# A change to a kernel

A Trainium2 kernel in raw Bass. Each change is traced through the code before it is run; then its result is given, and at the end why.

## The inputs

From the reference program:

~~~python
D_MODEL = 1024
BATCH = 1
SEQ = 512
DEPTH = 1
DEC_BATCH = 8
DEC_SEQ = 16
PAST_LEN = 512
CHUNK = 64
Q_BLOCK = 128
MIX_WIDTH = D_MODEL
SB_HEADS = 8
SB_HEAD_DIM = MIX_WIDTH // 2 // SB_HEADS
SB_WIDTH = SB_HEADS * SB_HEAD_DIM
MLA_HEADS = 8
MLA_NOPE_DIM = 64
MLA_ROPE_DIM = 32
MLA_V_DIM = (MIX_WIDTH - SB_WIDTH) // MLA_HEADS
MLA_WIDTH = MLA_HEADS * MLA_V_DIM
MLA_Q_RANK = 384
MLA_KV_RANK = 256
MLA_QK_DIM = MLA_NOPE_DIM + MLA_ROPE_DIM
MLA_SCALE = MLA_QK_DIM ** -0.5
ROPE_BASE = 10000.0
IN_SPLITS = (SB_WIDTH, 2 * SB_WIDTH, 3 * SB_WIDTH,
             3 * SB_WIDTH + MLA_Q_RANK, 3 * SB_WIDTH + MLA_Q_RANK + MLA_KV_RANK)
IN_WIDTH = 3 * SB_WIDTH + MLA_Q_RANK + MLA_KV_RANK + MLA_ROPE_DIM
PEER_HEADS = 8
PEER_N_KEYS = 128
PEER_N_EXPERTS = PEER_N_KEYS * PEER_N_KEYS
PEER_KEY_DIM = 256
PEER_HALF = PEER_KEY_DIM // 2
PEER_TOPK = 16
PEER_TOKEN_BLOCK = 256
ADA_SCALE = 0.5
NORM_EPS = 1e-6
kernel_name = 'sb_mla_peer_streaming_encoder_step'
def setup_inputs(seed: int = 0) -> dict:
    key = jax.random.key(seed)
    ks = iter(jax.random.split(key, 40))
    f32 = jnp.float32
    def nrm(shape, scale):
        return jax.random.normal(next(ks), shape, f32) * scale
    def gain(shape):
        return 1.0 + 0.02 * jax.random.normal(next(ks), shape, f32)
    L, D = DEPTH, D_MODEL
    return {
        'x_prompt': nrm((BATCH, SEQ, D), 1.0),
        'x_sample': nrm((DEC_BATCH, DEC_SEQ, D), 1.0),
        'c_prompt': nrm((BATCH, D), 1.0),
        'c_sample': nrm((DEC_BATCH, D), 1.0),
        'cache_sb_k': nrm((L, DEC_BATCH, PAST_LEN, SB_HEADS, SB_HEAD_DIM), 1.0),
        'cache_sb_v': nrm((L, DEC_BATCH, PAST_LEN, SB_HEADS, SB_HEAD_DIM), 1.0),
        'cache_mla_ckv': nrm((L, DEC_BATCH, PAST_LEN, MLA_KV_RANK), 1.0),
        'cache_mla_krope': nrm((L, DEC_BATCH, PAST_LEN, MLA_ROPE_DIM), 1.0),
        'w_ada': nrm((L, D, 6 * D), ADA_SCALE * D ** -0.5),
        'b_ada': nrm((L, 6 * D), 0.01),
        'g_mix_pre': gain((L, D)),
        'g_mix_post': gain((L, D)),
        'g_ffn_pre': gain((L, D)),
        'g_ffn_post': gain((L, D)),
        'w_in': nrm((L, D, IN_WIDTH), D ** -0.5),
        'g_q_lat': gain((L, MLA_Q_RANK)),
        'g_kv_lat': gain((L, MLA_KV_RANK)),
        'w_uq': nrm((L, MLA_Q_RANK, MLA_HEADS * MLA_QK_DIM), MLA_Q_RANK ** -0.5),
        'w_uk': nrm((L, MLA_KV_RANK, MLA_HEADS, MLA_NOPE_DIM), MLA_KV_RANK ** -0.5),
        'w_uv': nrm((L, MLA_KV_RANK, MLA_HEADS, MLA_V_DIM), MLA_KV_RANK ** -0.5),
        'g_sb_out': gain((L, SB_WIDTH)),
        'g_mla_out': gain((L, MLA_WIDTH)),
        'w_out': nrm((L, MIX_WIDTH, D), MIX_WIDTH ** -0.5),
        'w_peer_q': nrm((L, D, PEER_HEADS * PEER_KEY_DIM), D ** -0.5),
        'sub_keys_1': nrm((L, PEER_N_KEYS, PEER_HALF), PEER_HALF ** -0.5),
        'sub_keys_2': nrm((L, PEER_N_KEYS, PEER_HALF), PEER_HALF ** -0.5),
        'u_experts': nrm((L, PEER_N_EXPERTS, D), D ** -0.5),
        'v_experts': nrm((L, PEER_N_EXPERTS, D), 1.0),
    }
def setup_inputs(seed=0):
    import zlib
    import numpy as np
    out = dict(_drawn_inputs(seed))
    spreads = {}
    factors = {'g_ffn_post': 8.0, 'g_q_lat': 2.751}
    for name, (base, spread) in spreads.items():
        noise = np.random.default_rng([zlib.crc32(name.encode()), seed]).standard_normal(out[name].shape)
        drawn = base * np.exp(spread * noise) if base else spread * noise
        out[name] = jnp.asarray(drawn.astype(out[name].dtype))
    for name, factor in factors.items():
        out[name] = (out[name] * factor).astype(out[name].dtype)
    return out
~~~

## The kernel

This version passes the check below. Parts that the changes do not touch are left out, as marked.

~~~python
import math
from contextlib import ExitStack
import numpy as np
import concourse.bass as bass
from concourse import mybir
F32 = mybir.dt.float32
U32 = mybir.dt.uint32
BF16 = mybir.dt.bfloat16
F32R = mybir.dt.float32r
ALU = mybir.AluOpType
ACT = mybir.ActivationFunctionType
AX_X = mybir.AxisListType.X
P = 128
D = 1024
KD = D // P
SEQ = 512
NSEQ = 8
STEP = 16
PAST = 512
KEYS = PAST + STEP
N = SEQ + NSEQ * STEP
# ... lines 22 to 30 left out
SBW = H * HD
QR = 384
KVR = 256
# ... lines 34 to 47 left out
WIDE = 96
# ... lines 49 to 97 left out
    def wait(self, n=None):
        self.eng.wait_ge(self.sem, self.n if n is None else n)
def build(nc, A):
# ... lines 101 to 114 left out
    with ctx:
        PS = ctx.enter_context(nc.psum_tensor("PS", [P, 8, 512], F32))
        const = sb("const", 0, [P, NCONST])
        C = {k: const[:, a:a + n] for k, (a, n) in CCOL.items()}
        ident = C["ident"]
# ... lines 120 to 133 left out
def phase_condition_and_project(nc, A, env):
    sb, sem, PS, ident = (env[k] for k in ("sb", "sem", "PS", "ident"))
# ... lines 136 to 151 left out
    kT = sb("kT", 36, [P, SBW // P, N])
# ... lines 153 to 162 left out
    ada_psum, ada_ready = sem("ada_psum"), sem("ada_ready")
    x_sq, x_rstd, x_sqrt, xn_ready = sem("x_sq"), sem("x_rstd"), sem("x_sqrt"), sem("xn_ready")
    xT_psum, hT_ready, v_step = sem("xT_psum"), sem("hT_ready"), sem("v_step")
    q_psum, q_ready = sem("q_psum"), sem("q_ready")
# ... lines 167 to 180 left out
    with nc.Block() as block:
# ... lines 182 to 218 left out
        def _(act):
# ... lines 220 to 252 left out
            def upper_columns(g, i=0):
# ... lines 254 to 256 left out
                elif i == 0:
                    act.wait_ge(ada_psum, 1)
# ... lines 259 to 289 left out
        def _(pe):
            pe.wait_ge(const_in, 16)
            pe.wait_ge(vec_in, 16 * len(VECTORS))
            pe.transpose(PS[:, 1, 0:NV], vrow[:], ident[0:NV, 0:NV]).then_inc(small_T, 1)
            pe.wait_ge(c_in, 32)
            pe.transpose(PS[:, 0, 0:NC_ * KD], crow[:], ident[0:NC_ * KD, 0:NC_ * KD]).then_inc(small_T, 1)
# ... lines 296 to 303 left out
            mm.then_inc(ada_psum, 1)
# ... lines 305 to 353 left out
            for c in range(SBW // P):
                for b in range(2):
                    i = 2 * c + b
                    if i >= 2:
                        pe.wait_ge(q_ready, i - 1)
# ... lines 359 to 365 left out
        def _(dve):
# ... lines 367 to 377 left out
            dve.tensor_scalar(stat[:, 1, 0:NT], stat[:, 0, 0:NT], 1.0 / D, EPS, ALU.mult, ALU.add).then_inc(x_rstd, 1)
            dve.wait_ge(x_sqrt, 1)
            dve.reciprocal(stat[:, 2, 0:NT], stat[:, 1, 0:NT]).then_inc(x_rstd, 1)
            dve.wait_ge(ada_psum, 1)
            dve.wait_ge(small_ready, 1)
            m = 2 * KD
            dve.tensor_tensor(adaT[:, 0:m, :], PS[:, 2, 0:m * NC_].rearrange("p (m c) -> p m c", c=NC_),
                              vecT[:, VROW["b_ada"]:VROW["b_ada"] + m].unsqueeze(2).broadcast_to((P, m, NC_)), ALU.add).then_inc(ada_ready, 1)
            dve.wait_ge(ada_ready, 1)
            dve.tensor_scalar(coef[:, 0], adaT[:, SC1:SC1 + KD, :], 1.0, None, ALU.add).then_inc(ada_ready, 1)
            dve.wait_ge(ada_ready, 2)
            g = VROW["g_mix_pre"]
            dve.tensor_tensor(coef[:, 0], coef[:, 0], vecT[:, g:g + KD].unsqueeze(2).broadcast_to((P, KD, NC_)), ALU.mult).then_inc(ada_ready, 1)
            dve.wait_ge(ada_ready, 3)
# ... lines 392 to 422 left out
            for c in range(SBW // P):
                for b in range(2):
                    dve.wait_ge(q_psum, 2 * c + b + 1)
                    dve.tensor_scalar(qT[:, c, b * HALF:(b + 1) * HALF], PS[:, 6 + b, 0:HALF], SB_SCALE, None, ALU.mult).then_inc(q_ready, 1)
def modulate(dve, step, out, psum, scale, shift, t, b, done):
# ... lines 428 to 438 left out
    dve.tensor_tensor(dst, dst, h, ALU.add).then_inc(done, 1)
def phase_latents(nc, A, env):
    sb, sem, PS, C, ident = (env[k] for k in ("sb", "sem", "PS", "C", "ident"))
    vecT, stat, lat, junk, qT = (env[k] for k in ("vecT", "stat", "lat", "junk", "qT"))
    CQ, CK = QR // P, KVR // P
# ... lines 444 to 455 left out
    qz = [sb(f"qz{j}", 46 + 8 * j, [P, SBW // P, SEQ]) for j in range(2)]
# ... lines 457 to 486 left out
    with nc.Block() as block:
        @block.sync
        def _(sp):
            sp.dma_start(wuq[:], A["w_uq"][0].rearrange("(c p) m -> p c m", p=P)).then_inc(wuq_in, 16)
            sp.dma_start(gkv[:], A["g_kv_lat"].broadcast_to((P, KVR))).then_inc(gkv_in, 16)
# ... lines 492 to 501 left out
        def _(pool):
            pool.memset(krpad[:, :, 0:HD], 0.0).then_inc(pad_zero, 1)
            for j in range(2):
                pool.memset(qz[j][:], 0.0).then_inc(qz_ready, 1)
            pool.wait_ge(qz_ready, 2)
            for j in range(2):
# ... lines 508 to 510 left out
                pool.tensor_copy(qz[j][own], qT[own, :, 0:SEQ]).then_inc(qz_ready, 1)
        @block.scalar
        def _(act):
# ... lines 514 to 523 left out
            def latent_columns(t):
# ... lines 525 to 528 left out
                if t < PT:
                    act.activation(kmT[HD:QK, :, t * P:(t + 1) * P], src.unsqueeze(1).broadcast_to((ROPE, H, P)), ACT.Copy).then_inc(kr_evac, 1)
# ... lines 531 to 546 left out
        def _(pe):
            def latents(t):
# ... lines 549 to 561 left out
                pe.transpose(PS[0:QK, 1, KVR:KVR + P], krpad[:, t, :], ident).then_inc(cl_psum, 1)
# ... lines 563 to 615 left out
        def _(dve):
            step = Step(dve, l_step)
            dve.wait_ge(l_sq, 2 * NT)
            dve.tensor_scalar(stat[:, 3, 0:NT], stat[:, 3, 0:NT], 1.0 / QR, EPS, ALU.mult, ALU.add).then_inc(l_var, 1)
            dve.tensor_scalar(stat[:, 4, 0:NT], stat[:, 4, 0:NT], 1.0 / KVR, EPS, ALU.mult, ALU.add).then_inc(l_var, 1)
# ... lines 621 to 638 left out
            def latent_columns(t):
                dve.wait_ge(ql_psum, t + 1)
                dve.tensor_tensor(qlatT[:, :, t * P:(t + 1) * P], PS[:, 0, 0:QR].rearrange("p (c n) -> p c n", c=CQ),
                                  vecT[:, g:g + CQ].unsqueeze(2).broadcast_to((P, CQ, P)), ALU.mult).then_inc(ql_ready, 1)
            latent_columns(0)
            for t in range(NT):
# ... lines 645 to 660 left out
                step(dve.tensor_tensor(b, w, z, ALU.add))
# ... lines 662 to 668 left out
def phase_prompt_attention(nc, A, env):
    sb, sem, PS, C, ident = (env[k] for k in ("sb", "sem", "PS", "C", "ident"))
    stat, qz, kT, vt, qmT, kmT, vm = (env[k] for k in ("stat", "qz", "kT", "vt", "qmT", "kmT", "vm"))
    osT = sb("osT", 135, [P, SBW // P, N])
    omT = sb("omT", 145, [P, SBW // P, N])
    env["env"].update(osT=osT, omT=omT)
    t1 = sb("t1", 189, [P, 2, SEQ])
    t2 = sb("t2", 193, [P, 2, SEQ])
    pr = sb("pr", 197, [P, 2, SEQ])
    aT = sb("aT", 10, [P, 2, PT, P])
    pT = sb("pT", 14, [P, 2, PT, P])
    peak, total, inverse = stat[:, 3, 0:2], stat[:, 4, 0:2], stat[:, 5, 0:2]
    wada = [sb(f"wada_b{i}", (66, 123.5)[i], [P, KD, 2 * P]) for i in range(2)]
    wada_in = [sem(f"pa_wada_in{i}") for i in range(2)]
# ... lines 683 to 689 stand in the diff
    R = len(ROUNDS)
    assert 2 * R == NREST
    def W(r):
        return (ROUNDS[r][0] + 1) * P
    with nc.Block() as block:
        @block.sync
        def _(sp):
            for r in range(R):
                if r >= 2:
                    sp.wait_ge(S["ada_psum"], r - 1)
                c0 = (2 * KD + 2 * r) * P
# ... lines 701 to 711 stand in the diff
                w = W(r)
                act.wait_ge(S["z_psum"], r + 1)
                if r:
                    act.wait_ge(S["tail"], 2 * r)
                act.activation(t1[:, :, 0:w], PS[:, 0:2, 0:w], ACT.Abs).then_inc(S["z_abs"], 1)
                act.wait_ge(S["z_abs"], r + 1)
                act.activation(t1[:, :, 0:w], t1[:, :, 0:w], ACT.Exp, scale=-1.0).then_inc(S["soft1"], 1)
                act.wait_ge(S["soft1"], r + 1)
                act.activation(t1[:, :, 0:w], t1[:, :, 0:w], ACT.Ln, bias=1.0).then_inc(S["soft2"], 1)
            def softmax(r):
                w = W(r)
                act.wait_ge(S["s_bias"], r + 1)
                if r:
                    act.wait_ge(S["mT_psum"], r)
                for j in range(2):
                    act.activation(pr[:, j, 0:w], PS[:, 2 + j, 0:w], ACT.Exp, bias=peak[:, j:j + 1], scale=MLA_SCALE,
                                   accum_out=total[:, j:j + 1]).then_inc(S["p_exp"], 1)
            def transposed(r, dst, psum, done, used):
                i = ROUNDS[r][0]
                act.wait_ge(S[psum], r + 1)
                if r:
                    act.wait_ge(S[used], r)
                act.activation(dst[:, 0, 0:i + 1, :], PS[:, 4, 0:W(r)].rearrange("p (k n) -> p k n", n=P), ACT.Copy).then_inc(S[done], 1)
            act.preload_act_table_set("natural_log_exp_and_others")
            softmax(0)
# ... lines 737 to 743 stand in the diff
                    softplus(r + 1)
                act.wait_ge(S["om_psum"], r + 1)
                act.activation(omT[:, hp, i * P:(i + 1) * P], PS[:, 7, 0:P], ACT.Copy).then_inc(S["om_out"], 1)
                transposed(r, aT, "aT_psum", "aT0", "os_psum")
                if r + 1 < R:
                    transposed(r + 1, pT, "mT_psum", "mT0", "om_psum")
        @block.tensor
        def _(pe):
            def sb_scores(r):
                i, hp = ROUNDS[r]
# ... lines 754 to 760 stand in the diff
                if r:
                    pe.wait_ge(S["p_exp"], 2 * r)
                for j in range(2):
                    h = 2 * hp + j
                    pe.matmul(PS[:, 2 + j, 0:W(r)], qmT[:, h, i * P:(i + 1) * P], kmT[:, h, 0:W(r)], start=True, stop=False)
                    mm = pe.matmul(PS[:, 2 + j, i * P:(i + 1) * P], C["chunk_row"][0:QK, :], C["chunk_col"][0:QK, :], start=False, stop=True)
                mm.then_inc(S["s_psum"], 1)
            def transposes(r, src, need, count, free, done):
                for j in range(2):
                    pe.wait_ge(S[need], count)
# ... lines 771 to 773 left out
                    for k in range(ROUNDS[r][0] + 1):
                        mm = pe.transpose(PS[:, 4 + j, k * P:(k + 1) * P], src[:, j, k * P:(k + 1) * P], ident)
                mm.then_inc(S[done], 1)
            def values(r, v, wT, need, free, bank, done):
                i, hp = ROUNDS[r]
                for n in need:
                    pe.wait_ge(S[n], r + 1)
                if r:
                    pe.wait_ge(S[free], r)
                for j in range(2):
                    h = 2 * hp + j
                    for k in range(i + 1):
                        mm = pe.matmul(PS[j * HD:(j + 1) * HD, bank, 0:P], v[:, k, h * HD:(h + 1) * HD], wT[:, j, k, :],
                                       start=k == 0, stop=k == i)
# ... lines 788 to 793 stand in the diff
                        mm = pe.matmul(PS[:, 6, P + m * NC_:P + (m + COPIES) * NC_], wada[r % 2][:, k, j * P:(j + 1) * P],
                                       cT[:, k, :].unsqueeze(1).broadcast_to((P, COPIES, NC_)), start=k == 0, stop=k == KD - 1)
                mm.then_inc(S["ada_psum"], 1)
            sb_scores(0)
            mla_scores(0)
            for r in range(R):
                transposes(r, pr, "p_ready", 2 * (r + 1), (("aT0", r), ("aT1", r)), "mT_psum")
                if r + 1 < R:
                    mla_scores(r + 1)
                values(r, vm, pT, ("mT0", "mT1"), "om_out", 7, "om_psum")
                if r + 1 < R:
                    sb_scores(r + 1)
                conditioning(r)
                transposes(r, t2, "a_ready", r + 1, (("mT0", r + 1), ("mT1", r + 1)), "aT_psum")
                values(r, vt, aT, ("aT0", "aT1"), "os_out", 6, "os_psum")
        @block.vector
        def _(dve):
            def start(r):
                w = W(r)
                dve.wait_ge(S["s_psum"], r + 1)
                if r:
                    dve.wait_ge(S["p_ready"], 2 * r)
                dve.tensor_reduce(peak, PS[:, 2:4, 0:w], AX_X, ALU.max).then_inc(S["s_peak"], 1)
                dve.wait_ge(S["s_peak"], r + 1)
                dve.tensor_scalar(peak, peak, -MLA_SCALE, None, ALU.mult).then_inc(S["s_bias"], 1)
            def transposed(r, dst, psum, done, used):
                i = ROUNDS[r][0]
# ... lines 821 to 823 left out
                dve.tensor_copy(dst[:, 1, 0:i + 1, :], PS[:, 5, 0:W(r)].rearrange("p (k n) -> p k n", n=P)).then_inc(S[done], 1)
            def weights(r):
                w = W(r)
                start(r)
                dve.wait_ge(S["p_exp"], 2 * (r + 1))
                dve.reciprocal(inverse, total).then_inc(S["p_inv"], 1)
                dve.wait_ge(S["p_inv"], r + 1)
                for j in range(2):
                    dve.tensor_scalar(pr[:, j, 0:w], pr[:, j, 0:w], inverse[:, j:j + 1], None, ALU.mult).then_inc(S["p_ready"], 1)
# ... lines 833 to 842 stand in the diff
                for j in range(2):
                    rev = (lambda b: b[:, j, last::-1])
                    dve.tensor_tensor_scan(rev(t2), C["ones"][:, 0:1].broadcast_to((P, w)), rev(t1), 0.0, ALU.mult, ALU.add).then_inc(S["tail"], 1)
# ... lines 846 to 856 stand in the diff
            dve.wait_ge(S["ada_ready"], 1)
            dve.tensor_scalar(coef[:, 1], adaT[:, SC2:SC2 + KD, :], 1.0, None, ALU.add).then_inc(S["coef_step"], 1)
            dve.wait_ge(S["coef_step"], 1)
            g = VROW["g_ffn_pre"]
            dve.tensor_tensor(coef[:, 1], coef[:, 1], vecT[:, g:g + KD].unsqueeze(2).broadcast_to((P, KD, NC_)), ALU.mult
                              ).then_inc(S["coef_step"], 1)
def phase_sample_attention(nc, A, env):
    sb, sem, PS, C, ident = (env[k] for k in ("sb", "sem", "PS", "C", "ident"))
    stat, qT, kT, qmT, ckvT, krT, qabsT, osT, omT = (env[k] for k in ("stat", "qT", "kT", "qmT", "ckvT", "krT", "qabsT", "osT", "omT"))
    KBLK, CQ, CK = PAST // P, SBW // P, KVR // P
    flat = PS[:].rearrange("p b n -> p (b n)")
    z, s = flat[:, 0:KEYS], flat[:, 1024:1024 + KEYS]
    s_new = flat[:, 1024 + PAST:1024 + PAST + WIDE]
# ... lines 870 to 875 left out
    keyT = sb("keyT", 10, [P, CQ, PAST])
    latT = sb("latT", 66, [P, CK, PAST])
    rotT = sb("rotT", 70, [QK, PAST])
    qblk = sb("qblk", 72, [P, CQ, P])
    qabs = sb("qabs", 120.5, [P, CK, P])
    qrot = sb("qrot", 121.5, [QK, P])
    olatT = sb("olatT", 123.5, [P, CK, H, P])
    t1, t2, pr = sb("st1", 189, [P, KEYS]), sb("st2", 191.25, [P, KEYS]), sb("spr", 193.5, [P, KEYS])
# ... lines 884 to 890 stand in the diff
    turn = [S["turn0"], S["turn1"]]
    KV, OWN = CQ + CK + 1, 4
    PER = OWN + KV
    def new_cols(b, step=STEP):
        return bass.ds(SEQ + b * step, step)
    def wide(cols):
        return cols.unsqueeze(1).broadcast_to((cols.shape[0], WIDE // STEP, STEP))
    def loop(eng, body):
        with eng.Fori(0, NSEQ // 2 - 1) as pair:
            body(pair, 0, True, True)
            body(pair, 1, True, True)
        body(NSEQ // 2 - 1, 0, True, False)
        body(NSEQ // 2 - 1, 1, False, False)
    def place(e, n, caches):
        return 2 * KV + (PER if caches else OWN) * e + n
    def piece(pair, e, n, caches):
        return pair * (2 * PER) + place(e, n, caches)
    def parity(e, n, caches):
        return place(e, n, caches) % 2
    def before(pair, e, n, caches):
        return pair * PER + (place(e, n, caches) // 2 + 1)
    def weight_target(n, e):
        bank, dst = 4 + e, (pT, aT)[n // 2]
# ... lines 914 to 917 left out
        bank = 4 + e
# ... lines 919 to 928 left out
    def evacuate(eng, copy, mine, pair, e, ns, caches):
        for n in ns:
            if parity(e, n, caches) == mine:
                eng.wait_ge(S["turned"], piece(pair, e, n, caches) + 1)
                copy(*(weight_target(n, mine) if n < OWN else cache_target(n - OWN, mine))).then_inc(turn[mine], 1)
    with nc.Block() as block:
        @block.sync
        def _(sp):
# ... lines 937 to 945 left out
            sp.wait_ge(S["zeroed"], 6)
# ... lines 947 to 951 left out
            with sp.Fori(1, NSEQ // 2) as it:
                for e in range(2):
# ... lines 954 to 957 left out
                    sp.wait_ge(S["os_psum"], it * 2 + (e - 1))
                    load_values(it * 2 + e, e)
        @block.gpsimd
        def _(pool):
            for i in range(2):
                pool.memset(vnew[i][:], 0.0).then_inc(S["zeroed"], 1)
                pool.memset(cnew[i][:], 0.0).then_inc(S["zeroed"], 1)
                pool.memset(kr[i][:, :, 0:HD], 0.0).then_inc(S["zeroed"], 1)
# ... lines 966 to 979 stand in the diff
                return act.activation(dst, src, ACT.Copy)
            act.preload_act_table_set("natural_log_exp_and_others")
            act.sem_inc(turn[0], 1)
            act.sem_inc(S["ol_out"], 1)
            act.wait_ge(S["zeroed"], 9)
            evacuate_first(act, copy, 0, 0)
            def softplus(b):
                act.wait_ge(S["z_psum"], b + 1)
                act.activation(t1[:], z, ACT.Abs).then_inc(S["z_abs"], 1)
                act.wait_ge(S["z_abs"], b + 1)
                act.activation(t1[:], t1[:], ACT.Exp, scale=-1.0).then_inc(S["soft1"], 1)
                act.wait_ge(S["soft1"], b + 1)
                act.activation(t1[:], t1[:], ACT.Ln, bias=1.0).then_inc(S["soft2"], 1)
            def softmax(b):
# ... lines 994 to 1000 stand in the diff
                evacuate(act, copy, 0, pair, e, (0, 1), caches)
                act.wait_ge(S["ol_psum"], b + 1)
                act.activation(olatT[:, :, :, bass.ds(b * STEP, STEP)],
                               PS[:, 7, 0:CK * P].rearrange("p (c h q) -> p c h q", c=CK, h=H), ACT.Copy).then_inc(S["ol_out"], 1)
                if more:
                    softplus(b + 1)
                evacuate(act, copy, 0, pair, e, (2, 3), caches)
                if more:
                    softmax(b + 1)
                if caches:
                    evacuate(act, copy, 0, pair, e, range(OWN, OWN + KV - 3), caches)
                if more:
                    stick(b + 1)
                if caches:
                    evacuate(act, copy, 0, pair, e, range(OWN + KV - 3, PER), caches)
# ... lines 1016 to 1019 left out
            loop(act, body)
        @block.tensor
        def _(pe):
            def turn_piece(out, ins, bank, before):
                pe.wait_ge(turn[bank], before)
                for k, (o, i, idn) in enumerate(zip(out, ins, [ident] * len(ins))):
                    mm = pe.transpose(o, i, idn)
                mm.then_inc(S["turned"], 1)
            def cache_pieces(e, count, ns, bank_of, before):
                for n in ns:
                    bank = bank_of(n)
                    if n < CQ:
                        src, arrived, rows, width = kc[e], "kc_in", P, slice(n * P, (n + 1) * P)
                    elif n < CQ + CK:
                        src, arrived, rows, width = cc[e], "cc_in", P, slice((n - CQ) * P, (n - CQ + 1) * P)
                    else:
                        src, arrived, rows, width = kr[e], "kr_in", QK, slice(0, QK)
                    pe.wait_ge(IN[arrived][e], count)
                    turn_piece([PS[0:rows, 4 + bank, k * P:(k + 1) * P] for k in range(KBLK)],
                               [src[:, k, width] for k in range(KBLK)], bank, before(n))
            cache_pieces(0, 16, range(KV), lambda n: n % 2, lambda n: n // 2 + 1)
            pe.wait_ge(turn[0], (KV + 1) // 2 + 1)
            pe.wait_ge(turn[1], KV // 2 + 1)
            def scores(b):
                pe.wait_ge(S["qblk_ready"], b + 1)
# ... lines 1045 to 1051 stand in the diff
                    pe.matmul(s[:, 0:PAST], qabs[:, c, :], latT[:, c, :], start=c == 0, stop=False)
                pe.matmul(s[:, 0:PAST], qrot[:], rotT[:], start=False, stop=True)
                for c in range(CK):
                    pe.matmul(s_new, qabs[:, c, :], wide(ckvT[:, c, new_cols(b)]), start=c == 0, stop=False)
                pe.matmul(s_new, qrot[:], wide(krT[:, bass.ds(b * STEP, STEP)]), start=False, stop=True).then_inc(S["s_psum"], 1)
            scores(0)
            cache_pieces(1, 16, range(KV), lambda n: (KV + n) % 2, lambda n: (KV + n) // 2 + 1)
            def body(pair, e, more, caches):
                b = pair * 2 + e
                for w, (src, need) in enumerate(((pr, "p_ready"), (t2, "a_ready"))):
                    if w and more:
                        pe.wait_ge(S["logit"], b + 1)
                        scores(b + 1)
                    pe.wait_ge(S[need], b + 1)
                    n = 2 * w
                    bank = parity(e, n, caches)
                    turn_piece([PS[:, 4 + bank, k * P:(k + 1) * P] for k in range(KBLK)],
                               [src[:, k * P:(k + 1) * P] for k in range(KBLK)], bank, before(pair, e, n, caches))
                    turn_piece([PS[0:STEP, 5 - bank, 0:P]], [src[:, PAST:KEYS]], 1 - bank, before(pair, e, n + 1, caches))
                    pe.wait_ge(turn[bank], before(pair, e, n, caches) + 1)
                    pe.wait_ge(turn[1 - bank], before(pair, e, n + 1, caches) + 1)
                    if w == 0:
                        pe.wait_ge(IN["new_in"][e], pair * 32 + 32)
                        pe.wait_ge(S["ol_out"], b + 1)
                        for c in range(CK):
                            for k in range(KBLK + 1):
                                v = cc[e][:, k, c * P:(c + 1) * P] if k < KBLK else cnew[e][:, c * P:(c + 1) * P]
                                mm = pe.matmul(PS[:, 7, c * P:(c + 1) * P], v, pT[:, k, :], start=k == 0, stop=k == KBLK)
                        mm.then_inc(S["ol_psum"], 1)
                    else:
                        pe.wait_ge(IN["vc_in"][e], pair * 16 + 16)
                        pe.wait_ge(S["os_out"], b + 1)
                        for c in range(CQ):
                            for k in range(KBLK + 1):
                                v = vc[e][:, k, c * P:(c + 1) * P] if k < KBLK else vnew[e][:, c * P:(c + 1) * P]
                                mm = pe.matmul(PS[:, 6, c * P:(c + 1) * P], v, aT[:, k, :], start=k == 0, stop=k == KBLK)
                            if c == CQ - 1:
                                mm.then_inc(S["os_psum"], 1)
                            if caches and c:
                                cache_pieces(e, pair * 16 + 32, ((), (0, 1), (2, 3), (4, 5, 6))[c],
                                             lambda n: parity(e, OWN + n, caches), lambda n: before(pair, e, OWN + n, caches))
# ... lines 1093 to 1102 left out
        def _(dve):
            def copy(dst, src):
                return dve.tensor_copy(dst, src)
            def queries(b):
                for j in range(2):
                    rows = slice(j * HD, (j + 1) * HD)
                    diag = qblk[rows].rearrange("p c (h q) -> p (c h) q", q=STEP)[:, j::H + 2, :]
                    ins = dve.tensor_copy(diag, qT[rows, :, new_cols(b)])
                    if j:
                        ins.then_inc(S["qblk_ready"], 1)
                dve.tensor_copy(qabs[:].rearrange("p c (h q) -> p c h q", q=STEP), qabsT[:, :, :, bass.ds(b * STEP, STEP)]).then_inc(S["q_ready"], 1)
                dve.tensor_copy(qrot[:].rearrange("p (h q) -> p h q", q=STEP), qmT[:, :, new_cols(b)]).then_inc(S["q_ready"], 1)
            dve.sem_inc(turn[1], 1)
            dve.sem_inc(S["os_out"], 1)
            dve.wait_ge(S["zeroed"], 9)
            queries(0)
            evacuate_first(dve, copy, 1, 0)
            def weights(b, weights_turned):
                dve.wait_ge(S["s_psum"], b + 1)
                dve.tensor_reduce(peak, s, AX_X, ALU.max).then_inc(S["s_peak"], 1)
                dve.wait_ge(S["s_peak"], b + 1)
                dve.tensor_scalar(peak, peak, -MLA_SCALE, None, ALU.mult).then_inc(S["s_bias"], 1)
                dve.wait_ge(S["soft2"], b + 1)
                dve.scalar_tensor_tensor(out=t1[:], in0=z, scalar=0.0, in1=t1[:], op0=ALU.max, op1=ALU.add).then_inc(S["soft"], 1)
                dve.wait_ge(S["p_exp"], b + 1)
# ... lines 1128 to 1134 stand in the diff
                dve.wait_ge(S["tail"], b + 1)
                dve.tensor_tensor(t2[:], z, t2[:], ALU.subtract).then_inc(S["logit"], 1)
            weights(0, None)
            evacuate_first(dve, copy, 1, 1)
            queries(1)
            def body(pair, e, more, caches):
                b = pair * 2 + e
                evacuate(dve, copy, 1, pair, e, range(OWN), caches)
                if more:
                    weights(b + 1, pair * (2 * PER) + (2 * KV + (PER if caches else OWN) * e + OWN))
                if caches:
                    evacuate(dve, copy, 1, pair, e, range(OWN, PER), caches)
                    queries(b + 2)
                dve.wait_ge(S["os_psum"], b + 1)
                for j in range(2):
                    rows = slice(j * HD, (j + 1) * HD)
                    own = PS[rows, 6, :].rearrange("p (c q) -> p c q", q=STEP)[:, j::H + 2, :]
                    ins = dve.tensor_copy(osT[rows, :, new_cols(b)], own)
                ins.then_inc(S["os_out"], 1)
            loop(dve, body)
            dve.wait_ge(S["om_psum"], 1)
            dve.tensor_copy(omT[:, :, SEQ:N], PS[:, 4, :].rearrange("p (c n) -> p c n", c=CQ)).then_inc(S["om_out"], 1)
def phase_merge(nc, A, env):
    sb, sem, PS, C, ident = (env[k] for k in ("sb", "sem", "PS", "C", "ident"))
    vecT, adaT, coef, stat, x, hT, osT, omT = (env[k] for k in ("vecT", "adaT", "coef", "stat", "x", "hT", "osT", "omT"))
# ... lines 1160 to 1172 left out
    S = {n: sem("mg_" + n) for n in names}
# ... lines 1174 to 1179 left out
    with nc.Block() as block:
# ... lines 1181 to 1277 left out
        def _(dve):
# ... lines 1279 to 1283 left out
            for i in range(2):
                dve.tensor_copy(per_query[:, i].rearrange("p k (s q) -> p k s q", q=STEP),
                                gated[:, i, :, 1:NC_].unsqueeze(3).broadcast_to((P, KD, NSEQ, STEP))).then_inc(S["gated"], 1)
# ... lines 1287 to 1292 left out
            dve.tensor_scalar(stat[:, 0, 0:2 * NT], PS[:, 0, 0:2 * NT], 1.0 / SBW, EPS, ALU.mult, ALU.add).then_inc(S["g_var"], 1)
# ... lines 1294 to 1296 left out
            def factor(row, t, squared, var, sqrt, done):
                dve.wait_ge(S[squared], t + 1)
                dve.tensor_scalar(stat[:, row, t:t + 1], stat[:, row, t:t + 1], 1.0 / D, EPS, ALU.mult, ALU.add).then_inc(S[var], 1)
                dve.wait_ge(S[sqrt], t + 1)
                dve.reciprocal(stat[:, row + 1, t:t + 1], stat[:, row, t:t + 1]).then_inc(S[done], 1)
# ... lines 1302 to 1305 left out
            for t in range(NT):
# ... lines 1307 to 1309 left out
                dve.scalar_tensor_tensor(out=v, in0=PS[:, 2:4, :], scalar=stat[:, 1, 2 * t + 1:2 * t + 2], in1=v,
                                         op0=ALU.mult, op1=ALU.add).then_inc(S["y_ready"], 1)
# ... lines 1312 to 1318 left out
                dve.tensor_tensor(x[:, t, :], x[:, t, :], y[:, t, :], ALU.add).then_inc(S["x1_ready"], 1)
# ... lines 1320 to 1323 left out
def phase_keys(nc, A, env):
    sb, sem, PS, C, ident = (env[k] for k in ("sb", "sem", "PS", "C", "ident"))
# ... lines 1326 to 1353 left out
    S = {n: sem("pk_" + n) for n in names}
    sk_in = sem("pk_sk_in")
    with nc.Block() as block:
# ... lines 1357 to 1386 left out
        def _(act):
            act.wait_ge(S["sk_psum"], 1)
            act.activation(skey[:].rearrange("p i n -> p (i n)"), PS[:, 7, 0:2 * P], ACT.Copy).then_inc(S["sk_ready"], 1)
            def queries(t, g):
                act.wait_ge(S["q_psum"], t * (NQ // 4) + g + 1)
                if t >= 2:
                    act.wait_ge(S["s_psum"], 4 * (t - 1))
                act.activation(qp[t % 2][:, 4 * g:4 * g + 4, :], PS[:, g % 2, :].rearrange("p (m n) -> p m n", m=4), ACT.Copy
                               ).then_inc(S["q_ready"], 1)
            for t in range(NT):
                queries(t, 0)
                for g in range(4):
# ... lines 1399 to 1402 left out
                    act.wait_ge(S["s_psum"], 4 * t + g + 1)
# ... lines 1404 to 1416 left out
        def _(pe):
# ... lines 1418 to 1422 left out
            def queries(t, g):
                i = t * (NQ // 4) + g
                if i >= 2:
                    pe.wait_ge(S["q_ready"], i - 1)
# ... lines 1427 to 1432 left out
            for t in range(NT):
                queries(t, 0)
                for g in range(4):
                    if g < 3:
                        queries(t, g + 1)
                    pe.wait_ge(S["q_ready"], t * (NQ // 4) + g + 1)
# ... lines 1439 to 1445 left out
                    mm.then_inc(S["s_psum"], 1)
            pe.wait_ge(S["q_ready"], NT * (NQ // 4))
# ... lines 1448 to 1462 left out
        def _(dve):
# ... lines 1464 to 1483 left out
            for t in range(NT):
# ... lines 1485 to 1501 left out
                flat = besti[:, 0].rearrange("p h k -> p (h k)")
# ... lines 1503 to 1519 left out
                dve.tensor_tensor(hot[:].rearrange("p n k m -> p (n k) m"),
                                  rank[:].rearrange("p h i k -> p (h i k)").unsqueeze(2).broadcast_to((P, NQ * TOPK, TOPK)),
                                  slot[:].unsqueeze(1).broadcast_to((P, NQ * TOPK, TOPK)), ALU.is_equal).then_inc(S["hot_ready"], 1)
# ... lines 1523 to 1528 left out
            dve.tensor_tensor(gate, gate, totals.unsqueeze(3).broadcast_to((P, NT, H, TOPK)), ALU.mult).then_inc(S["gates"], 1)
# ... lines 1530 to 1556 left out
def phase_gates(nc, A, env):
    sb, sem, PS, C, sel = (env[k] for k in ("sb", "sem", "PS", "C", "sel"))
# ... lines 1559 to 1575 left out
    S = {n: sem("gt_" + n) for n in "marked hot_ready weighed hot_used table_ready".split()}
# ... lines 1577 to 1580 left out
    def loop(eng, body, edge=None):
        def groups(pair, e, i, last):
            for g in range(G):
                body(pair * (2 * PB) + i * G + (e * PB + g), g, e, i * (G * G) + g * G, pair * (2 * TB) + i * (G * G) + (e * TB + g * G),
                     last and g == G - 1)
        def block_of_tokens(pair, e, last):
            if edge:
                edge(pair, e)
            with eng.Fori(0, INNER - int(last)) as i:
                groups(pair, e, i, False)
            if last:
                groups(pair, e, INNER - 1, True)
        with eng.Fori(0, BLOCKS // 2 - 1) as pair:
            for e in range(2):
                block_of_tokens(pair, e, False)
        for e in range(2):
            block_of_tokens(BLOCKS // 2 - 1, e, e == 1)
    with nc.Block() as block:
# ... lines 1599 to 1622 left out
        def _(dve):
            def body(n, g, e, at, token, last):
                dve.wait_ge(S["hot_used"], n + 1)
                dve.tensor_tensor(first[g][:, 0:G - 1, :], C["iota"].unsqueeze(1).broadcast_to((P, G - 1, NKEYS)),
                                  sel[:, 0, bass.ds(token, G - 1)].unsqueeze(2).broadcast_to((P, G - 1, NKEYS)), ALU.is_equal
                                  ).then_inc(S["marked"], 1)
                col = bass.ds(token + (G - 1), 1)
                dve.tensor_scalar(first[g][:, G - 1, :], C["iota"], sel[:, 0, col], sel[:, 2, col], ALU.is_equal, ALU.mult)
                dve.tensor_tensor(second[g][:], C["iota"].unsqueeze(1).broadcast_to((P, G, NKEYS)),
                                  sel[:, 1, bass.ds(token, G)].unsqueeze(2).broadcast_to((P, G, NKEYS)), ALU.is_equal
                                  ).then_inc(S["hot_ready"], 1)
            loop(dve, body)
        @block.tensor
        def _(pe):
            pe.sem_inc(S["hot_used"], G)
            def body(n, g, e, at, token, last):
                pe.wait_ge(S["hot_ready"], n + 1)
                pe.wait_ge(S["weighed"], n + 1)
                pe.wait_ge(S["table_ready"], n + 1)
                for j in range(G):
                    mm = pe.matmul(PS[:, g, j * NKEYS:(j + 1) * NKEYS], second[g][:, j, :], first[g][:, j, :], start=True, stop=True)
                mm.then_inc(S["hot_used"], 1)
            loop(pe, body)
        @block.scalar
        def _(act):
# ... lines 1648 to 1657 left out
            def body(n, g, e, at, token, last):
                if not last:
                    weigh(n + 1, (g + 1) % G, token + G)
                act.wait_ge(S["hot_used"], n + G + 1)
                act.activation(stage[e][:, :, bass.ds(at, G)], PS[:, g, :].rearrange("p (n i) -> p i n", n=G),
                               ACT.Copy).then_inc(S["table_ready"], 1)
            weigh(0, 0, 0)
            loop(act, body, edge)
def phase_experts(nc, A, env):
    sb, sem, PS, ident = (env[k] for k in ("sb", "sem", "PS", "ident"))
# ... lines 1668 to 1670 left out
    QUAD = 4
# ... lines 1672 to 1681 left out
    R = len(rows)
# ... lines 1683 to 1688 left out
    S = {n: sem("ex_" + n) for n in names}
# ... lines 1690 to 1706 left out
    with nc.Block() as block:
        @block.sync
        def _(sp):
            def body(i, first, last):
                for q in range(QUAD):
                    if not first:
                        sp.wait_ge(S["uT_psum"], i * (2 * QUAD) + 2 * (q + 1 - UR))
                        sp.dma_start(u[q][:], A["u_experts"][0, bass.ds(i * (QUAD * P) + q * P, P), :]).then_inc(u_in[q], 16)
                    if first and q == 0:
                        sp.wait_ge(env["gates_stored"][0], 16 * (BLK // 2 + 1))
                        sp.wait_ge(env["gates_stored"][1], 16 * (BLK // 2))
                        sp.wait_ge(env["gates_parts"][0], 16)
                        sp.dma_start(gt[0][:], A["gates"][0:BLK, :, 0:QUAD, :].rearrange("b p c n -> p b c n")).then_inc(g_in[0], 16)
                    if first and q < 2:
                        continue
                    sp.wait_ge(S["v_lo"], i * QUAD + q - 1)
                    sp.dma_start(vraw[q % 2][:], A["v_experts"][0, bass.ds(i * (QUAD * P) + q * P, P), :]).then_inc(v_in[q % 2], 16)
# ... lines 1724 to 1764 left out
        def _(act):
# ... lines 1766 to 1789 left out
            for q in range(NCH):
# ... lines 1791 to 1802 left out
                act.wait_ge(S["s_psum"], q + 1)
# ... lines 1804 to 1814 left out
        def _(pe):
# ... lines 1816 to 1824 left out
            def hidden(i, q, fresh):
# ... lines 1826 to 1833 left out
                mm.then_inc(S["s_psum"], 1)
# ... lines 1835 to 1844 left out
            def body(i, first, last):
                if first:
                    turn(0, 0, 0, True, True)
                    turn(0, 0, 1, True)
                for q in range(QUAD):
                    more = not (last and q == QUAD - 1)
                    if more:
                        turn(i, q + 1, 0, first)
                    hidden(i, q, first and q == 0)
                    if more:
                        turn(i, q + 1, 1, first)
                    if not (first and q == 0):
                        outputs(i - 1 if q == 0 else i, (q - 1) % QUAD, first and q == 1, False)
                if last:
                    outputs(i, QUAD - 1, False, True)
            quads(pe, body)
        @block.vector
        def _(dve):
# ... lines 1863 to 1866 left out
            def gathered(n):
# ... lines 1868 to 1870 left out
                if kind == "u":
                    dve.wait_ge(row_in[n % R], 16 * (n // R + 1))
# ... lines 1873 to 1881 left out
                dve.wait_ge(row_in[n % R], 16 * (n // R + 1))
                if j == 0:
                    dve.tensor_scalar(vacc[:, t, :], row[:], egate[:, t, j:j + 1], None, ALU.mult).then_inc(S["summed"], 1)
                else:
                    dve.wait_ge(S["summed"], k)
                    dve.scalar_tensor_tensor(out=vacc[:, t, :], in0=row[:], scalar=egate[:, t, j:j + 1], in1=vacc[:, t, :],
                                             op0=ALU.mult, op1=ALU.add).then_inc(S["summed"], 1)
            def variance(t):
                dve.wait_ge(S["f_sq"], t + 1)
                dve.tensor_scalar(stat[:, 0, t:t + 1], stat[:, 0, t:t + 1], 1.0 / D, EPS, ALU.mult, ALU.add).then_inc(S["f_var"], 1)
            def finish(t):
# ... lines 1893 to 1899 left out
                dve.tensor_tensor(y[t], y[t], x[:, t, :], ALU.add).then_inc(S["y_ready"], 1)
# ... lines 1901 to 1948 left out
~~~

## The check

Each version is built for the chip and then run in the instruction-level simulator with its race detector on. The run must end, and the outputs must be finite and agree with the reference within bounds. A version can fail by a data race, a semaphore race, a deadlock, NaN or inf, wrong values, a read of memory that it has not written, or a refusal by the build. The simulator fills memory that was never written with NaN and refuses most reads of bytes that still belong to an earlier tile.

## Change 1, to the kernel above

~~~diff
--- before.py
+++ after.py
@@ -683,7 +683,7 @@
     NREST = NM - 2 * KD
     rest = PS[:, 6, P:P + NREST * NC_]
     adaT, coef, vecT, cT = (env[k] for k in ("adaT", "coef", "vecT", "cT"))
-    names = ("ada_psum ada_ready coef_step z_psum s_psum z_abs s_peak s_bias soft1 soft2 soft soft_kept tail logit logit_kept a_ready p_exp p_inv p_ready "
+    names = ("ada_psum ada_ready coef_step z_psum s_psum z_abs s_peak s_bias soft1 soft2 soft tail logit a_ready p_exp p_inv p_ready "
              "mT_psum aT_psum mT0 mT1 aT0 aT1 om_psum os_psum om_out os_out").split()
     S = {n: sem("pa_" + n) for n in names}
     ROUNDS = [(i, hp) for i in range(PT) for hp in range(H // 2)]
@@ -701,11 +701,7 @@
                 sp.dma_start(wada[r % 2][:], A["w_ada"][0].rearrange("(k p) m -> p k m", p=P)[:, :, c0:c0 + 2 * P]).then_inc(wada_in[r % 2], 16)
         @block.gpsimd
         def _(pool):
-            for r, (i, hp) in enumerate(ROUNDS):
-                d = slice(i * P, i * P + P)
-                for buf, mask, op, need, done in ((t1, "keep", ALU.mult, "soft", "soft_kept"), (t2, "drop", ALU.add, "logit", "logit_kept")):
-                    pool.wait_ge(S[need], r + 1)
-                    pool.tensor_tensor(buf[:, :, d], buf[:, :, d], C[mask].unsqueeze(1).broadcast_to((P, 2, P)), op).then_inc(S[done], 1)
+            pass
         @block.scalar
         def _(act):
             def softplus(r):
@@ -737,7 +733,7 @@
             softplus(0)
             transposed(0, pT, "mT_psum", "mT0", "om_psum")
             for r, (i, hp) in enumerate(ROUNDS):
-                act.wait_ge(S["logit_kept"], r + 1)
+                act.wait_ge(S["logit"], r + 1)
                 act.activation(t2[:, :, 0:W(r)], t2[:, :, 0:W(r)], ACT.Exp).then_inc(S["a_ready"], 1)
                 if r + 1 < R:
                     softmax(r + 1)
@@ -754,7 +750,8 @@
                 if r:
                     pe.wait_ge(S["logit"], r)
                 for j in range(2):
-                    mm = pe.matmul(PS[:, j, 0:W(r)], qz[j][:, hp, i * P:(i + 1) * P], kT[:, hp, 0:W(r)], start=True, stop=True)
+                    pe.matmul(PS[:, j, 0:W(r)], qz[j][:, hp, i * P:(i + 1) * P], kT[:, hp, 0:W(r)], start=True, stop=False)
+                    mm = pe.matmul(PS[:, j, i * P:(i + 1) * P], ident, C["drop"], start=False, stop=True)
                 mm.then_inc(S["z_psum"], 1)
             def mla_scores(r):
                 i, hp = ROUNDS[r]
@@ -788,6 +785,8 @@
                 mm.then_inc(S[done], 1)
             def conditioning(r):
                 pe.wait_ge(wada_in[r % 2], 16 * (r // 2 + 1))
+                if r:
+                    pe.wait_ge(S["os_out"], r)
                 for j in range(2):
                     m = 2 * r + j
                     for k in range(KD):
@@ -833,10 +832,14 @@
                 dve.wait_ge(S["soft2"], r + 1)
                 dve.scalar_tensor_tensor(out=t1[:, :, 0:w], in0=PS[:, 0:2, 0:w], scalar=0.0, in1=t1[:, :, 0:w],
                                          op0=ALU.max, op1=ALU.add).then_inc(S["soft"], 1)
+            def attended(r):
+                i, hp = ROUNDS[r]
+                dve.wait_ge(S["os_psum"], r + 1)
+                dve.tensor_copy(osT[:, hp, i * P:(i + 1) * P], PS[:, 6, 0:P]).then_inc(S["os_out"], 1)
             weights(0)
             for r, (i, hp) in enumerate(ROUNDS):
                 w = W(r)
-                dve.wait_ge(S["soft_kept"], r + 1)
+                dve.wait_ge(S["soft"], r + 1)
                 if r:
                     dve.wait_ge(S["aT_psum"], r)
                 last = w - 1
@@ -846,11 +849,12 @@
                 dve.wait_ge(S["tail"], 2 * (r + 1))
                 dve.tensor_tensor(t2[:, :, 0:w], PS[:, 0:2, 0:w], t2[:, :, 0:w], ALU.subtract).then_inc(S["logit"], 1)
                 transposed(r, pT, "mT_psum", "mT1", "om_psum")
+                if r:
+                    attended(r - 1)
                 if r + 1 < R:
                     weights(r + 1)
                 transposed(r, aT, "aT_psum", "aT1", "os_psum")
-                dve.wait_ge(S["os_psum"], r + 1)
-                dve.tensor_copy(osT[:, hp, i * P:(i + 1) * P], PS[:, 6, 0:P]).then_inc(S["os_out"], 1)
+            attended(R - 1)
             dve.wait_ge(S["ada_psum"], R)
             dve.tensor_tensor(adaT[:, 2 * KD:NM, :], rest.rearrange("p (m c) -> p m c", c=NC_),
                               vecT[:, 2 * KD:NM].unsqueeze(2).broadcast_to((P, NREST, NC_)), ALU.add).then_inc(S["ada_ready"], 1)
@@ -884,7 +888,7 @@
     aT, pT = sb("saT", 196, [P, KBLK + 1, P]), sb("spT", 198.5, [P, KBLK + 1, P])
     wuv = sb("wuv_again", 203, [P, CK, SBW])
     peak, total, inverse = stat[:, 3, 0:1], stat[:, 4, 0:1], stat[:, 5, 0:1]
-    names = ("zeroed qblk_ready q_ready z_psum s_psum z_abs soft1 soft2 soft soft_kept tail logit logit_kept a_ready s_peak s_bias "
+    names = ("zeroed qblk_ready q_ready z_psum s_psum z_abs soft1 soft2 soft tail logit a_ready s_peak s_bias "
              "p_exp p_inv p_ready turned turn0 turn1 ol_psum ol_out os_psum os_out om_psum om_out wuv_in").split()
     S = {n: sem("sa_" + n) for n in names}
     IN = {n: [sem(f"sa_{n}{i}") for i in range(2)] for n in ("kc_in", "vc_in", "cc_in", "kr_in", "new_in")}
@@ -966,14 +970,6 @@
             pool.memset(qblk[:], 0.0).then_inc(S["zeroed"], 1)
             pool.memset(aT[:, KBLK, :], 0.0).then_inc(S["zeroed"], 1)
             pool.memset(pT[:, KBLK, :], 0.0).then_inc(S["zeroed"], 1)
-            def body(pair, e, more, caches):
-                b = pair * 2 + e
-                new = slice(PAST, KEYS)
-                pool.wait_ge(S["soft"], b + 1)
-                pool.tensor_tensor(t1[:, new], t1[:, new], C["new_keep"], ALU.mult).then_inc(S["soft_kept"], 1)
-                pool.wait_ge(S["logit"], b + 1)
-                pool.tensor_tensor(t2[:, new], t2[:, new], C["new_drop"], ALU.add).then_inc(S["logit_kept"], 1)
-            loop(pool, body)
         @block.scalar
         def _(act):
             def copy(dst, src):
@@ -994,7 +990,7 @@
                 act.wait_ge(S["s_bias"], b + 1)
                 act.activation(pr[:], s, ACT.Exp, bias=peak, scale=MLA_SCALE, accum_out=total).then_inc(S["p_exp"], 1)
             def stick(b):
-                act.wait_ge(S["logit_kept"], b + 1)
+                act.wait_ge(S["logit"], b + 1)
                 act.activation(t2[:], t2[:], ACT.Exp).then_inc(S["a_ready"], 1)
             def body(pair, e, more, caches):
                 b = pair * 2 + e
@@ -1045,7 +1041,8 @@
                 for c in range(CQ):
                     pe.matmul(flat[:, 0:PAST], qblk[:, c, :], keyT[:, c, :], start=c == 0, stop=c == CQ - 1)
                 for c in range(CQ):
-                    mm = pe.matmul(flat[:, PAST:PAST + WIDE], qblk[:, c, :], wide(kT[:, c, new_cols(b)]), start=c == 0, stop=c == CQ - 1)
+                    pe.matmul(flat[:, PAST:PAST + WIDE], qblk[:, c, :], wide(kT[:, c, new_cols(b)]), start=c == 0, stop=False)
+                mm = pe.matmul(flat[:, PAST:PAST + WIDE], ident, wide(C["new_drop"]), start=False, stop=True)
                 mm.then_inc(S["z_psum"], 1)
                 pe.wait_ge(S["q_ready"], (b + 1) * 2)
                 for c in range(CK):
@@ -1128,7 +1125,7 @@
                 dve.reciprocal(inverse, total).then_inc(S["p_inv"], 1)
                 dve.wait_ge(S["p_inv"], b + 1)
                 dve.tensor_scalar(pr[:], pr[:], inverse, None, ALU.mult).then_inc(S["p_ready"], 1)
-                dve.wait_ge(S["soft_kept"], b + 1)
+                dve.wait_ge(S["soft"], b + 1)
                 if weights_turned is not None:
                     dve.wait_ge(S["turned"], weights_turned)
                 dve.tensor_tensor_scan(t2[:, ::-1], C["ones"][:, 0:1].broadcast_to((P, KEYS)), t1[:, ::-1], 0.0, ALU.mult, ALU.add).then_inc(S["tail"], 1)
~~~

### Trace

1. The hunks in order:
   - Prompt names: `soft_kept` and `logit_kept` go.
   - Prompt gpsimd: the two masked updates of `t1` and `t2` on the diagonal block become `pass`.
   - Prompt scalar: the exponential of `t2` waits on `logit`.
   - `sb_scores`: the score group in banks 0 and 1 stays open and a matmul of `ident` with `C["drop"]` closes it.
   - `conditioning`: a wait on `os_out >= r` before bank 6.
   - Prompt vector: new `attended(r)`, scan waits on `soft`, the bank 6 copy moves one round later, with `attended(R - 1)` after the loop.
   - Sample: same names removed, Pool loop removed, `stick` and the scan wait on `logit` and `soft`, and `wide(C["new_drop"])` is added into bank 1.

2. Prompt score operands. The matmul gives `ident.T @ drop`, so row q receives row q of `drop`. The removed code used `C[mask].unsqueeze(1).broadcast_to((P, 2, P))`, so `drop` is `[128, 128]`. The output `PS[:, j, i * P:(i + 1) * P]` is 128 columns. For i=0 it is 0:128 and W=128; for i=1 it is 128:256 and W=256; for i=3 it is 384:512 and W=512. Each stays in bank j, and each is covered by the open group. The Trainium skill's PSUM page says a matmul without the first flag adds where the written bit is set; the preceding `start=True` matmul set exactly columns 0:W. Nothing else writes banks 0 and 1 between the two. The addition lands on the right elements.

3. Do the operands exist in time? `const` is one tile and PE passed `const_in >= 16` in the first phase. PE already reads `C["chunk_row"]` and `ident` from it. The dtype matches the constant matmuls used in `mla_scores`. No fresh writer is needed.

4. Arithmetic. Before: softplus(z) times keep, then z minus tail plus drop. Now z' = z + drop, softplus(z') = max(z',0) + ln(1+exp(-|z'|)). For a large negative finite drop the first term is 0, the exponential is 0 and the log is 0, so masked columns contribute 0 to the suffix sum, as keep did. Then z' - tail is still hugely negative and its exponential is 0. In allowed columns drop adds 0. A question: would an infinite mask give 0 times infinity in the matmul? The definition of `drop` is left out, so that cannot be decided here. A finite mask gives the old answer, provided `keep` and `drop` are complements, as their names and joint use indicate.

5. Prompt t1 and t2 hazards with Pool gone. `t1`: ACT Abs/Exp/Ln, DVE `soft`, scan waits `soft >= r+1`. The next writer, `softplus(r + 1)`, waits `tail >= 2(r+1)`, two increments per round, so both scans are complete. `t2`: the scan of round r waits `aT_psum >= r`, so PE finished reading it. Subtract waits both tails and increments `logit`; ACT's exponential waits `logit >= r+1`; PE waits `a_ready`. PE rewrites banks 0 and 1 for r+1 after `logit >= r+1`, which follows the last DVE read. Closed.

6. Bank 6. `attended(r)` reads columns 0:128. PE writes bank 6 in `conditioning(r)` and `values(r, vt, ...)`. Round 0: conditioning(0) has no wait, and no reader has yet begun. Then values(0) raises `os_psum` to 1. Round 1: DVE runs its scan and subtract, the pT copy, then attended(0), making `os_out` 1. PE's conditioning(1) waits for 1, so the delayed read cannot meet the conditioning write. At r=8 the wait needs 8, which attended(7) in DVE round 8 provides. At r=15 it needs 15, from attended(14). The final attended(15) waits `os_psum >= 16`; PE writes nothing after that. The `rest` read follows on the same engine and waits `ada_psum >= R`. The moved read would race without the new wait, and that wait is present.

7. Does the new wait close a cycle? In round r PE does transposes of pr, mla_scores(r+1), MLA values, sb_scores(r+1), then waits `os_out >= r`. DVE, to reach attended(r-1), needs `soft`, `aT_psum >= r` (PE round r-1), its tails, `mT_psum >= r+1` (PE earlier in round r) and `os_psum >= r` (PE round r-1). None lies behind conditioning(r). The pT copy also has an unseen wait among left-out lines; its argument names `om_psum`, whose round r-1 increment is also earlier. DVE next enters weights(r+1), needing `s_psum >= r+2` and ACT's softmax and softplus; PE issued both score groups before conditioning(r). ACT for softmax(r+1) needs `s_bias >= r+2` from the start of weights(r+1), and softplus(r+1) needs `z_psum >= r+2`. The aT copy needs `aT_psum >= r+1`, behind conditioning(r), but DVE has passed attended(r-1) by then. No cycle for r=1, 8 or 15.

8. Accumulation bits in bank 6: conditioning's starting matmul clears the bank's bits, but values groups are complete before and after it, and data is not cleared. The reordered copy changes no PE order. The pending 0:128 result is read before conditioning in any case.

9. Sample scores. `C["new_drop"]` was added to `t2[:, PAST:KEYS]`, hence `[128, 16]`. `wide` makes `[128, 6, 16]`, 96 elements, matching `flat[:, 512:608]`, all in bank 1. The group: c=0 starts, c=1..3 accumulate, the ident matmul closes it. `z` reads only 512:528, the first copy. Row h*16+q keeps its own mask through ident. One `z_psum` increment per b remains, on the last matmul; TensorE completes matmuls in order according to the Trainium skill's TensorE page.

10. Sample hazards. ACT rewrites `t1` for b+1 after `z_psum >= b+2`, which PE raises after `logit >= b+1`, itself after the scan. `stick` reads `t2` after `logit`. The scan waits `soft >= b+1`, and `weights_turned` still protects `t2` from PE. Pool's memsets keep nine `zeroed` increments: six in the loop, three after; waits for 9 stay satisfied. The removed Pool loop produced only the two deleted semaphores, and both consumers in each phase were retargeted.

11. Forecast. No certain fault is met. The riskiest new access is the delayed DVE read of bank 6 beside the conditioning writes; `pe.wait_ge(S["os_out"], r)` closes it without a cycle. The residual doubt is the unseen mask value. A pass is expected.

Verdict before the run: it passes the check (chance of passing: 93 in 100).

### Result

The version passed the check. It also gave the right result on a Trainium2 chip.

## Why change 1 passed

A near version failed with a data race:

~~~text
PsumBankConflict: PSUM bank conflict (core 0): PE WRITE(PS) and the earlier DVE READ(PS) both use PSUM bank 6, partitions 0-31, and nothing orders them: the earlier instruction is DVE instruction #144 and engine PE is only synchronized with DVE instructions through #143.
Prior Instruction I-3295 : DVE TensorCopy wait:S[pa_os_psum]>=1 out=[dt.float32@osT_1838_set:[[2560, 128], [1, 128]]] in=[dt.float32@PS_set+3072:[[4096, 128], [1, 128]]]  update:S[pa_os_out]++1
[cut]
~~~

From that version to this one:

~~~diff
--- before.py
+++ after.py
@@ -786,4 +786,6 @@
             def conditioning(r):
                 pe.wait_ge(wada_in[r % 2], 16 * (r // 2 + 1))
+                if r:
+                    pe.wait_ge(S["os_out"], r)
                 for j in range(2):
                     m = 2 * r + j
~~~

The fragile place is PSUM bank 6. Change 1 moves the copy of `PS[:, 6, 0:P]` one round later, into `attended(r - 1)`, after the pT copy of round r.

`conditioning(r)` writes the same bank from column `P` up. The bytes differ, but the PSUM page forbids a TensorE write and a VectorE read on one bank and quadrant at once.

Before the move, the copy of round r-1 came earlier on DVE than the round r pT copy. That copy raises `mT1`, and `values(r, vm, ...)` waits for r+1 of it ahead of `conditioning(r)`. Now the read follows that increment, so the old chain stops short.

The near version lacks only `if r: pe.wait_ge(S["os_out"], r)`. Its message names a DVE read of `PS_set+3072`, which is 6 × 512, waiting `pa_os_psum` >= 1: `attended(0)`. PE is synchronized only through #143, likely the pT copy just before #144. The PE write is not named; it is likely `conditioning(1)`.

With the wait, round 1 needs `os_out` 1 and round 15 needs 15, from `attended(14)`. The DVE path to `attended(r - 1)` needs nothing behind `conditioning(r)`, so no cycle forms.

The masks moved into the matmul keep the old ordering through `soft` and `logit`.

The trace in hindsight. Step 6 decided it: the delayed read is closed by the new `os_out` wait, and the near version's race confirms that the wait is needed. Step 7 supplied the other half, that the wait closes no cycle. No step's conclusion is false, but step 6's words that `conditioning(0)` has no wait hold only for `os_out`: it still waits on `wada_in[0]`. Step 4 left the values of `drop` and `keep` open, since their definitions are left out, and assumed that they are complements; the pass shows that the tested masks give finite results within the bounds. Step 7 also touched an unprinted wait in `transposed`; the run ending settles that it does not deadlock. Step 3 rested on the constant tile being loaded, which the pass supports.

To carry over. When a PSUM read moves later past a semaphore increment that used to cover it, check every other-engine access, read or write, to the same bank, even at disjoint columns, for a wait that still covers the read, such as one on the read's own increment, and check that this wait closes no cycle.
